# A change to a kernel

A Trainium2 kernel in raw Bass. Each change is traced through the code before it is run; then its result is given, and at the end why.

## The inputs

From the reference program:

~~~python
D_MODEL = 1024
BATCH = 1
SEQ = 2048
DEPTH = 1
HEAD_DIM = 64
ATTN_WIDTH = D_MODEL // 2
N_HEADS = ATTN_WIDTH // HEAD_DIM
N_KV_HEADS = 2
KV_GROUP = N_HEADS // N_KV_HEADS
KV_WIDTH = N_KV_HEADS * HEAD_DIM
WINDOW = 128
ATTN_BLOCK = 128
ROPE_THETA = 10000.0
NEG_INF = -1e30
LRU_WIDTH = D_MODEL - ATTN_WIDTH
LRU_BLOCKS = 8
LRU_BLOCK_DIM = LRU_WIDTH // LRU_BLOCKS
CONV_WIDTH = 4
LRU_C = 8.0
MIX_WIDTH = ATTN_WIDTH + LRU_WIDTH
IN_WIDTH = ATTN_WIDTH + 2 * KV_WIDTH + 2 * LRU_WIDTH
N_EXPERTS = 64
TOP_K = 8
N_GROUPS = 8
TOPK_GROUPS = 4
D_EXPERT = D_MODEL // 4
ROUTED_SCALE = 2.5
MOE_BLOCK = 128
ALPHA = (2.0 * DEPTH) ** 0.25
BETA = (8.0 * DEPTH) ** -0.25
NORM_EPS = 1e-5
kernel_name = "hymba_swa_rglru_moe_deepnorm"
_drawn_inputs = setup_inputs
def setup_inputs(seed: int = 0) -> dict:
    key = jax.random.key(seed)
    ks = jax.random.split(key, 32)
    L = DEPTH
    f32 = jnp.float32
    def nrm(k, shape, scale):
        return jax.random.normal(k, shape, f32) * scale
    u = jax.random.uniform(ks[8], (L, LRU_WIDTH), f32, minval=0.9, maxval=0.999)
    s = u ** (1.0 / LRU_C)
    lam = jnp.log(s) - jnp.log1p(-s)
    return {
        "x": nrm(ks[0], (BATCH, SEQ, D_MODEL), 1.0),
        "w_in": nrm(ks[1], (L, D_MODEL, IN_WIDTH), D_MODEL ** -0.5),
        "conv_w": nrm(ks[2], (L, CONV_WIDTH, LRU_WIDTH), CONV_WIDTH ** -0.5),
        "conv_b": nrm(ks[3], (L, LRU_WIDTH), 0.02),
        "w_rg": nrm(ks[4], (L, LRU_BLOCKS, LRU_BLOCK_DIM, LRU_BLOCK_DIM), LRU_BLOCK_DIM ** -0.5),
        "b_rg": nrm(ks[5], (L, LRU_WIDTH), 0.02),
        "w_ig": nrm(ks[6], (L, LRU_BLOCKS, LRU_BLOCK_DIM, LRU_BLOCK_DIM), LRU_BLOCK_DIM ** -0.5),
        "b_ig": nrm(ks[7], (L, LRU_WIDTH), 0.02),
        "lam": lam,
        "sinks": nrm(ks[9], (L, N_HEADS), 0.5),
        "g_attn": 1.0 + nrm(ks[10], (L, ATTN_WIDTH), 0.02),
        "g_lru": 1.0 + nrm(ks[11], (L, LRU_WIDTH), 0.02),
        "w_out": nrm(ks[12], (L, MIX_WIDTH, D_MODEL), MIX_WIDTH ** -0.5 * BETA),
        "ln1_g": 1.0 + nrm(ks[13], (L, D_MODEL), 0.02),
        "ln1_b": nrm(ks[14], (L, D_MODEL), 0.02),
        "w_router": nrm(ks[15], (L, D_MODEL, N_EXPERTS), D_MODEL ** -0.5),
        "e_bias": nrm(ks[16], (L, N_EXPERTS), 0.01),
        "w_gate": nrm(ks[17], (L, N_EXPERTS, D_MODEL, D_EXPERT), D_MODEL ** -0.5),
        "w_up": nrm(ks[18], (L, N_EXPERTS, D_MODEL, D_EXPERT), D_MODEL ** -0.5),
        "w_down": nrm(ks[19], (L, N_EXPERTS, D_EXPERT, D_MODEL), D_EXPERT ** -0.5 * BETA),
        "ws_gate": nrm(ks[20], (L, D_MODEL, D_EXPERT), D_MODEL ** -0.5),
        "ws_up": nrm(ks[21], (L, D_MODEL, D_EXPERT), D_MODEL ** -0.5),
        "ws_down": nrm(ks[22], (L, D_EXPERT, D_MODEL), D_EXPERT ** -0.5 * BETA),
        "ln2_g": 1.0 + nrm(ks[23], (L, D_MODEL), 0.02),
        "ln2_b": nrm(ks[24], (L, D_MODEL), 0.02),
    }
def setup_inputs(seed=0):
    import zlib
    import numpy as np
    out = dict(_drawn_inputs(seed))
    spreads = {}
    factors = {'b_rg': 4.924, 'b_ig': 4.215, 'sinks': 4.88, 'ln2_g': 2.912, 'ln2_b': 2.849}
    for name, (base, spread) in spreads.items():
        noise = np.random.default_rng([zlib.crc32(name.encode()), seed]).standard_normal(out[name].shape)
        drawn = base * np.exp(spread * noise) if base else spread * noise
        out[name] = __import__('jax').numpy.asarray(drawn.astype(out[name].dtype))
    for name, factor in factors.items():
        out[name] = (out[name] * factor).astype(out[name].dtype)
    return out
~~~

## The kernel

This version passes the check below. Parts that the changes do not touch are left out, as marked.

~~~python
from contextlib import ExitStack
import numpy as np
import concourse.bass as bass
from concourse import mybir
P = 128
D = 1024
SEQ = 2048
TILES = SEQ // P
KC = D // P
HD = 64
HEADS = 8
KVH = 2
ATT = 512
LRU = 512
LC = LRU // P
TAPS = 4
IN_W = 1792
Q_COL, KV_COL, XR_COL, YG_COL = 0, 512, 768, 1280
GROUP = 4
GT = GROUP * P
GROUPS = TILES // GROUP
EXPERTS = 64
TOP_K = 8
EGROUPS = 8
EG_SIZE = EXPERTS // EGROUPS
TOPK_GROUPS = 4
FE = 256
ROUTED_SCALE = 2.5
BLOCKS = SEQ * TOP_K // P + EXPERTS
QUADS = 4
QP = P // QUADS
PIECE = (D + EXPERTS) // QUADS
WIDE = PIECE + EXPERTS // QUADS
ROWS = SEQ + P
ALPHA = 2.0 ** 0.25
EPS = 1e-5
NEG = -1e30
LRU_C = 8.0
W_SLOTS = 2
# ... lines 40 to 45 stand in the diff
WORDS = BLOCKS + AHEAD
NEXT_BIT, RANK_BIT, FIRST_BIT = 6, 12, 19
F = mybir.dt.float32
FR = mybir.dt.float32r
I32 = mybir.dt.int32
U32 = mybir.dt.uint32
ALU = mybir.AluOpType
ACT = mybir.ActivationFunctionType
AX = mybir.AxisListType
def carry_wait(eng, passed):
    eng.sem_inc(passed, 1)
class Bank:
    def __init__(self, ctx, nc, name, shape, sem):
        self.tile = ctx.enter_context(nc.psum_tensor(name, shape, F))
        self.full = sem(name + "_full")
# ... lines 61 to 73 left out
def bcast(ap, axis, n):
    pairs = [list(x) for x in ap.ap]
    pairs.insert(axis, [0, n])
    return bass.AP(tensor=ap.tensor, offset=ap.offset, ap=pairs)
def wo_view(raw_gu):
    return raw_gu[:].rearrange("p s k n -> p (s k n)").rearrange("p (k n) -> p k n", n=D)
def mixed_view(raw_d, n):
    return raw_d[:, 0, n, :].rearrange("p (k n) -> p k n", k=KC)
def mixer(nc, x, w_in, conv_w, conv_b, w_rg, b_rg, w_ig, b_ig, lam, sinks, g_attn, g_lru,
          ident, ident_h, cos_h, sin_h, mask_h, maskf_h, split_d, mixed, ssa, ssl,
          w_out, raw_gu, raw_d, wo_hi, wo_lo, shared, early):
    wo_in, wohi_s, wolo_s, mixed_in = early
    spent = []
    with ExitStack() as ctx:
        def sb(name, shape, dt=F):
            return ctx.enter_context(nc.sbuf_tensor(name, shape, dt))
        def sem(name):
            spent.append(nc.alloc_semaphore(name=name))
# ... lines 92 to 104 left out
        rows = sb("rows", [(TAPS + 5) * LC, P])
# ... lines 106 to 109 left out
        sp = sb("sp", [P, 8, LC])
# ... lines 111 to 120 left out
        V = sb("V", [P, GROUP + 1, P])
# ... lines 122 to 125 left out
        mx, nm, ds, es, den, dtot, rden = (small[:, i, :] for i in range(7))
# ... lines 127 to 141 left out
        T = {name: Use(psT[k % 2]) for k, name in enumerate(names)}
# ... lines 143 to 169 left out
        def raw_pieces(b):
            c = b % LC
            if b < LC:
                return [(slice(4 * h, 4 * h + 4), raw_xr[h](slice(0, 4), c)) for h in range(2)]
            if c < 2:
                return [(slice(0, KC), raw_yg01[:, :, c * P:(c + 1) * P])]
            return [(slice(4 * h, 4 * h + 4), raw_yg23[h][:, :, (c - 2) * P:(c - 1) * P]) for h in range(2)]
# ... lines 177 to 227 left out
        def _(sp_):
# ... lines 229 to 245 left out
            def load_wo(q):
                dst = wo_view(raw_gu)[:, 2 * q:2 * q + 2, :]
                if q >= 2:
                    sp_.dma_start(dst, w_out[0, 2 * q * P:(2 * q + 2) * P, :].rearrange("(k p) n -> p k n", p=P)).then_inc(wo_in[q], 16)
                    return
                for j in range(KVH):
                    rows = w_out[0, j * ATT // KVH:(j + 1) * ATT // KVH, :].rearrange("(c d) n -> d c n", d=HD)
                    sp_.dma_start(dst[j * HD:(j + 1) * HD], rows[:, 2 * q:2 * q + 2, :]).then_inc(wo_in[q], 16)
# ... lines 254 to 261 left out
            for h, t_ in enumerate((RG, IG)):
# ... lines 263 to 317 left out
            for n in range(2):
                sp_.dma_start(mixed_view(raw_d, n), mixed[n]).then_inc(mixed_in[n], 16)
# ... lines 320 to 363 left out
        def _(act):
            with nc.allow_non_contiguous_dma("small constants"):
                act.dma_start(lamc, lam[0].rearrange("(c p) -> p c", p=P)).then_inc(ident_lam_in, 16)
                act.dma_start(rows[0:TAPS * LC, :], conv_w[0].rearrange("k (c p) -> (k c) p", p=P)).then_inc(rows_in, 16)
                for i, v in ((0, conv_b), (1, b_rg), (2, b_ig), (4, g_lru)):
                    at = (TAPS + i) * LC
                    act.dma_start(rows[at:at + LC, :], v[0].rearrange("(c p) -> c p", p=P)).then_inc(rows_in, 16)
                at = (TAPS + 3) * LC
                for j in range(KVH):
                    act.dma_start(rows[at:at + LC, j * HD:(j + 1) * HD],
# ... lines 374 to 411 left out
            def sigmoid(name, dst, bias, c, g):
# ... lines 413 to 418 left out
                nc.scalar.activation(dst[:, c, :], u.tile[:], ACT.Sigmoid, bias=bias[:, c:c + 1]).then_inc(u.bank.done, 1)
# ... lines 420 to 454 left out
            def exps(i):
                act.wait_ge(ds_s, i + 1)
                nc.scalar.activation(es, ds, ACT.Exp)
# ... lines 458 to 553 left out
            for c in range(KC):
                act.wait_ge(wo_in[c // 2], 32 if c < 4 else 16)
                nc.scalar.activation(wo_hi[:, c, :], wo_view(raw_gu)[:, c, :], ACT.Copy).then_inc(wohi_s, 1)
            square_o(TILES - 1)
        @block.vector
        def _(dve):
            def low_x(t, g):
                u = T["x", t, g]
                dve.wait_ge(xhi_s, GROUP * g + t + 1)
                at = slice(t * P, (t + 1) * P)
                nc.vector.tensor_tensor(xT[1][:, :, at], u.tile[:], xT[0][:, :, at], ALU.subtract).then_inc(u.bank.done, 1)
# ... lines 565 to 569 left out
            def low_qkv():
                for n in range(4):
                    raw, cols = (raw_q, slice(0, KV_COL)) if n < 2 else (raw_kv, slice(KV_COL, XR_COL))
                    ks = slice(4 * (n % 2), 4 * (n % 2) + 4)
# ... lines 574 to 626 left out
            def gate(c, g):
# ... lines 628 to 633 left out
            def rope_part(part, i):
# ... lines 635 to 645 left out
                last = nc.vector.tensor_tensor(r1[:, :, 1, :], v[:, :, 0, :], s1, ALU.mult)
                if part:
                    if i % GROUP == GROUP - 1:
                        nc.vector.tensor_copy(V[:, 0, :], u.tile[:, P:2 * P])
                    last = nc.vector.tensor_copy(V[:, i % GROUP + 1, :], u.tile[:, P:2 * P])
                last.then_inc(u.bank.done, 1)
# ... lines 652 to 668 left out
            def scores_max(i):
# ... lines 670 to 677 left out
                nc.vector.tensor_tensor(ds, nm, nsink[:], ALU.subtract).then_inc(ds_s, 1)
# ... lines 679 to 709 left out
            for g in range(GROUPS):
# ... lines 711 to 779 left out
                if g < GROUPS - 1:
                    for c in range(LC):
                        gate(c, g)
            scan(GROUPS - 1, range(2, LC))
            divide(TILES - 1)
            for c in range(LC):
                gate(c, GROUPS - 1)
# ... lines 787 to 791 left out
            for c in range(WO_EARLY):
                dve.wait_ge(wohi_s, c + 1)
                nc.vector.tensor_tensor(wo_lo[:, c, :], wo_view(raw_gu)[:, c, :], wo_hi[:, c, :],
# ... lines 795 to 797 left out
        def _(pe):
# ... lines 799 to 825 left out
            def qkv(i):
                t = i % GROUP
                for name, col, n, pieces in (("q", Q_COL, ATT, 2), ("kv", KV_COL, 2 * P, 4)):
# ... lines 829 to 832 left out
                    for p, (w, x_, k) in enumerate(passes):
# ... lines 834 to 924 left out
            def turn_rows():
# ... lines 926 to 929 left out
                nc.tensor.transpose(u.tile[:, 0, 0:n], rows[:], ident[0:n, 0:n]).then_inc(u.bank.full, 1)
# ... lines 931 to 967 left out
class Step:
    def __init__(self, turn, k):
        self.n, self.turn, self.slot = turn * 2 + k, turn + k // 2, k % 2
    def next(self):
        return Step(self.turn, 1) if self.slot == 0 else Step(self.turn, 2)
    def wait(self, eng, sem, behind=0, per=1, of=None):
        eng.wait_ge(sem, (self.n + 1 - behind) * per + ((of - per) if of else 0))
# ... lines 975 to 977 left out
    def wait_slot(self, eng, sems, behind=0, per=1):
        eng.wait_ge(sems[self.slot], (self.turn + 1 - behind) * per)
def nothing(s):
    pass
def two_deep(eng, steps, head, tail):
# ... lines 983 to 995 left out
    last = steps // 2 - 1
    both(Step(last, 1), Step(last, 0))
    for f in tails:
        f(Step(last, 1))
def loads_ahead(eng, steps, load, store, last_store=None):
    load(Step(0, 0))
    with eng.Fori(0, steps // 2 - 2) as i:
        for k in range(2):
            load(Step(i, k + 1))
            store(Step(i, k))
    turn = steps // 2 - 2
    load(Step(turn, 1))
    for n in range(4):
        (store if n < 2 or last_store is None else last_store)(Step(turn, n))
def output_and_route(nc, passed, x, w_out, ln1_g, ln1_b, w_router, e_bias, ident, before_h, mixed, ssa, ssl,
                     htab, hT_d, mask, cum, raw_gu, raw_d, wo_hi, wo_lo, early, prefetch, row_out, hT_out, wt_out, acc, kept_out, spent, ahead, load_consts):
    wohi_s, wolo_s, mixed_in = early[1:]
    s_hi, s_lo, psG, psA, shared_in, hi_s, lo_s, first_in, gu_s = ahead
# ... lines 1014 to 1016 left out
    with ExitStack() as ctx:
        def sb(name, shape, dt=F):
            return ctx.enter_context(nc.sbuf_tensor(name, shape, dt))
        def ps(name, shape):
            return ctx.enter_context(nc.psum_tensor(name, shape, F))
        def sem(name):
            used_up.append(nc.alloc_semaphore(name=name))
            return used_up[-1]
        wo = wo_view(raw_gu)
        wr = sb("wrouter", [P, KC, EXPERTS])
        before = sb("before", [P, EGROUPS, EGROUPS])
# ... lines 1028 to 1033 left out
        mT = [mixed_view(raw_d, i) for i in range(2)]
# ... lines 1035 to 1166 left out
        def _(act):
# ... lines 1168 to 1191 left out
            def split_high(c):
                if c == 0:
                    act.wait_ge(shared_in, 16 * 3)
                nc.scalar.activation(s_hi[:, 2 * c:2 * c + 2, :], raw_gu[:, 1, 2 * c:2 * c + 2, :], ACT.Copy).then_inc(hi_s, 1)
# ... lines 1196 to 1218 left out
        def _(dve):
# ... lines 1220 to 1261 left out
            def group_scores(r):
# ... lines 1263 to 1267 left out
                for i in range(w):
                    at = slice(i * EGROUPS, (i + 1) * EGROUPS)
                    last = nc.vector.tensor_tensor(sel[:, at, :, :], bcast(s[:, at, :], 2, 2), bcast(b, 2, 2), ALU.add)
                link(last)
                first = sel[:, 0:G, 0, :]
                partner = bass.AP(tensor=first.tensor, offset=first.offset + 1,
# ... lines 1274 to 1285 left out
            def allowed(r):
# ... lines 1287 to 1292 left out
                for i in range(w):
                    last = nc.vector.max(top[:, i, :], msel[:, i, :])
                link(last)
                for i in range(w):
                    last = nc.vector.match_replace(out=rep[:, i, :], in_to_replace=top[:, i, :], in_values=msel[:, i, :],
                                                   imm_value=4 * NEG)
                link(last)
# ... lines 1300 to 1312 left out
            def split_low(c):
                dve.wait_ge(hi_s, c + 1)
                nc.vector.tensor_tensor(s_lo[:, 2 * c:2 * c + 2, :], raw_gu[:, 1, 2 * c:2 * c + 2, :], s_hi[:, 2 * c:2 * c + 2, :],
# ... lines 1316 to 1356 left out
        def _(pe):
            passes = ((mT_hi, wo_hi), (mT_hi, wo_lo), (mT_lo, wo_hi))
            def half(n, acc, k0, hf):
                for part, (left, right) in enumerate(passes):
# ... lines 1361 to 1375 left out
            def first_tile():
                pe.wait_ge(mhi_s, 1)
                for part, (left, right) in enumerate(passes):
# ... lines 1379 to 1433 left out
def gather_pieces(nc, htab, to, at, done):
    for g in range(QUADS):
        nc.gpsimd.indirect_dma_start(out=to[:, g, 0:PIECE], out_offset=None, in_=htab.rearrange("r a w -> (r a) w"),
                                     in_offset=bass.IndirectOffsetOnAxis(ap=at[:, g:g + 1], axis=0)).then_inc(done, 16)
def place_and_share(nc, ident, consts, place_in, mask, cum, dpf, dbf, table, n_turns, idx, pidx, tails_s, xg, gi, gi_s, x_in,
                    shared_in, raw_gu, raw_d, htab, hT_d, acc, prefetch_first, prefetch_second, row_out, hT_out, wt_out, kept_out, acc_out, spent, ahead, first_weights):
    s_hi, s_lo, psG, psO, _, _, _, _, gu_s = ahead
    trif, iota, token, blockno = consts
    hT, hT_hi, hT_lo, away, split, guhi_s, gulo_s, loaded = first_weights
# ... lines 1443 to 1445 left out
    with ExitStack() as ctx:
        def sb(name, shape, dt=F):
            return ctx.enter_context(nc.sbuf_tensor(name, shape, dt))
        def ps(name, shape):
            return ctx.enter_context(nc.psum_tensor(name, shape, F))
        def sem(name):
            return ctx.enter_context(nc.semaphore(name))
# ... lines 1453 to 1480 left out
        be = sb("be", [P, 4, 2])
# ... lines 1482 to 1526 left out
        d_pieces = [(raw_d[:, 1, c, :], s_d[:, 0, c, :], s_d[:, 1, c, :]) for c in range(FE // P)]
        PIECES = len(d_pieces)
        block = ctx.enter_context(nc.Block())
        halves = (slice(0, KC // 2), slice(KC // 2, KC))
# ... lines 1531 to 1593 left out
        def _(act):
# ... lines 1595 to 1610 left out
            def places(n):
                if compared(n):
                    act.wait_ge(away_s, n // 3 + 1)
                else:
# ... lines 1615 to 1619 left out
                    for k in range(TOP_K):
                        last = nc.scalar.activation(away[n % 2][:, k, :], iota[:, 0:P], ACT.Abs, scale=-1.0, bias=dpf[:, n, k:k + 1])
                    last.then_inc(abs_s, 1)
# ... lines 1623 to 1628 left out
                    nc.scalar.activation(OP[n % RING][:], away[n % 2][:], ACT.Relu, scale=token[:, TILES + n:TILES + n + 1],
                                         bias=token[:, n:n + 1]).then_inc(hotp_s, 1)
            high(2)
            for k in range(2):
                act.wait_ge(wt_out[k], 16 * TILES // 2)
            silu(0)
            for raw, hi, lo in d_pieces:
                nc.scalar.activation(hi, raw, ACT.Copy).then_inc(shared_hi_s, 1)
            for n in range(EARLY):
                if n + 1 < EARLY:
                    silu(n + 1)
                high_HT(n)
                if n + 3 < EARLY:
                    high(n + 3)
# ... lines 1643 to 1650 stand in the diff
                for t in dispatched(n):
                    places(t)
                if n == EARLY - 3:
                    for t in dispatched(n + 1):
                        places(t)
        @block.vector
        def _(dve):
            done = [0]
            def link(ins):
                done[0] += 1
                ins.then_inc(seq, 1)
                dve.wait_ge(seq, done[0])
            def low(n):
                dve.wait_ge(hThi_s, n - DONE + 1)
# ... lines 1665 to 1693 left out
            def positions():
# ... lines 1695 to 1698 left out
                for n in range(TILES):
                    last = nc.vector.max(d8[:, n, :], dm[:, n, :])
                link(last)
# ... lines 1702 to 1716 left out
            def indices():
# ... lines 1718 to 1724 left out
                for a in range(QUADS):
                    for g in range(QUADS):
                        last = nc.vector.tensor_scalar(pidx[a * QP:(a + 1) * QP, :, g], idx[g * QP:(g + 1) * QP, :], float(QUADS), float(a),
                                                       ALU.mult, ALU.add)
                last.then_inc(idx_s, 1)
# ... lines 1730 to 1745 left out
            def codes():
# ... lines 1747 to 1749 left out
                at = be[:, 0, :]
                for q, bit in ((1, RANK_BIT), (2, NEXT_BIT)):
                    link(nc.vector.scalar_tensor_tensor(out=be[:, 0, :], in0=be[:, q, :], scalar=float(1 << bit), in1=at,
                                                        op0=ALU.mult, op1=ALU.add))
                nc.vector.scalar_tensor_tensor(out=code[:], in0=be[:, 3, :], scalar=float(1 << FIRST_BIT), in1=at,
# ... lines 1755 to 1762 left out
            def split_low(pieces, first):
                for n, (raw, hi, lo) in enumerate(pieces):
# ... lines 1765 to 1786 left out
            for n in range(EARLY):
# ... lines 1788 to 1796 left out
                if n == EARLY - 2:
                    indices()
                    dve.wait_ge(guhi_s, 1)
                    nc.vector.tensor_tensor(split[:, 1, halves[0], :], raw_gu[:, 0, halves[0], :], split[:, 0, halves[0], :],
# ... lines 1801 to 1814 left out
        def _(pe):
            pe.wait_ge(cast_s, 3)
            nc.tensor.matmul(psC[:, 0:EXPERTS], ones[:], cumb[:, TILES, :], start=True, stop=True).then_inc(count_s, 1)
            def row_ranks():
                pe.wait_ge(tri_s, 1)
                for hf in range(2):
                    t8 = slice(hf * 8, hf * 8 + 8)
# ... lines 1822 to 1855 left out
            def down(n):
# ... lines 1857 to 1862 left out
                for hf in range(2):
                    for part, (left, right) in enumerate(((HT_hi, 0), (HT_hi, 1), (HT_lo, 0))):
# ... lines 1865 to 1874 left out
            row_ranks()
            turn_H(0)
            gate_up(2, (0, 1, 2))
            down(0)
            for n in range(1, EARLY):
                turn_H(n)
                if n + 2 < EARLY:
                    gate_up(n + 2, (0,))
                    down(n)
                    gate_up(n + 2, (1, 2))
                for t in dispatched(n):
                    dispatch(t)
                if n == EARLY - 2:
                    nc.tensor.matmul(psD[:, 0:BLOCKS], zr[:, 0:P], zr[:], start=False, stop=True, skip_group_check=True).then_inc(disp_s, 1)
# ... lines 1889 to 1898 stand in the diff
        def sb(name, shape, dt=F):
            return ctx.enter_context(nc.sbuf_tensor(name, shape, dt))
        def ps(name, shape):
            return ctx.enter_context(nc.psum_tensor(name, shape, F))
        def sem(name):
            return ctx.enter_context(nc.semaphore(name))
        HALF = KC // 2
        gu_hi, gu_lo = gu[:, :, 0], gu[:, :, 1]
        sb("gap5", [P, 112])
        d_hi = sb("d_hi", [P, 2, FE // P, D], FR)
        d_lo = sb("d_lo", [P, 2, FE // P, D], FR)
        xT_hi = [sb(f"xT_hi{i}", [P, KC, P], FR) for i in range(2)]
        xT_lo = [sb(f"xT_lo{i}", [P, KC, P], FR) for i in range(2)]
        xF = [sb(f"xF{i}", [P, KC + 1, P]) for i in range(2)]
# ... lines 1913 to 1921 left out
        gate_in, up_in, down_in = loaded
# ... lines 1923 to 1940 left out
        def load(eng, ap, high):
            _, v = nc.values_load_multi_w_load_instructions(
                ap, engines=[eng.engine], min_val=0, max_val=high,
                skip_runtime_bounds_check_because="the tables hold block counts and expert numbers clamped on the chip")
# ... lines 1945 to 1947 left out
        class Entry:
# ... lines 1949 to 1957 left out
            def slot(self):
# ... lines 1959 to 1961 left out
        def entries(eng, first, n):
            ap = table[0:1, first:first + n] if isinstance(first, int) else table[0:1, bass.ds(first, n)]
            return [Entry(v) for v in load(eng, ap, (1 << FIRST_BIT + 1) - 1)]
        GU_SPLITS = 2
        def parts(raw, slot):
            def piece(t, at, k):
                return t[:, bass.ds(at, 1) if not isinstance(at, int) else slice(at, at + 1), k, :].rearrange("p a k n -> p (a k) n")
            for t, hi, lo, k in ((wgu, gu_hi, gu_lo, slice(0, HALF)), (wgu, gu_hi, gu_lo, slice(HALF, KC)),
                                 (wd, d_hi, d_lo, slice(0, FE // P))):
                yield piece(t, raw, k), piece(hi, slot, k), piece(lo, slot, k)
        def when_first(eng, entry, body):
            with eng.If(entry.first() > 0):
                body()
            with eng.Else():
                eng.sem_inc(passed, 1)
        def steps(i):
            for n in range(TURN):
                s = Step(i * (TURN // 2) + n // 2, n % 2)
                yield n, s, n % 2
        def turns(eng, body):
            nt = eng.value_load(n_turns[0:1, 0:1], min_val=0, max_val=BLOCKS // TURN)
            with eng.Fori(0, BLOCKS // TURN // BUNCH) as j:
                with eng.If(j * BUNCH < nt):
                    with eng.Fori(0, BUNCH) as q:
                        i = j * BUNCH + q
                        with eng.If(i < nt):
                            body(i)
                        with eng.Else():
                            eng.sem_inc(passed, 1)
                with eng.Else():
                    eng.sem_inc(passed, 1)
            return nt
        @block.sync
        def _(sp):
            with sp.Fori(0, EXPERTS // W_SLOTS - 1) as i:
# ... lines 1997 to 2002 stand in the diff
                            sp.wait_ge(dlo_s, before)
# ... lines 2004 to 2013 stand in the diff
                carry_wait(sp, passed)
# ... lines 2015 to 2022 stand in the diff
                pool.wait_ge(turned_s, b - 1)
                nc.gpsimd.tensor_copy(gi[b % 2][:], pidx[:, b, :]).then_inc(gi_s, 1)
                pool.wait_ge(gi_s, b + 1)
                gather_pieces(nc, htab, xg[b % 2], gi[b % 2], x_in[b % 2])
            for k in range(2):
                pool.wait_ge(acc_out[k], 16 * EARLY // 2)
            def body(i):
                for n, s, k in steps(i):
                    pool.wait_ge(next_gi_s, s.n + 1)
                    carry_wait(pool, passed)
                    gather_pieces(nc, htab, xg[k], gi[k], x_in[k])
                    s.wait(pool, si_s)
                    s.wait(pool, y_s)
                    pool.wait_ge(added[1 - k], (s.turn + k) * 16)
                    carry_wait(pool, passed)
                    nc.gpsimd.indirect_dma_start(out=acc, out_offset=bass.IndirectOffsetOnAxis(ap=si[k][:, 0:1], axis=0),
# ... lines 2039 to 2042 left out
            carry_wait(pool, passed)
        @block.scalar
        def _(act):
            def high_x(nth, slot):
                act.wait_ge(turned_s, nth)
                nc.scalar.activation(xT_hi[slot][:], xF[slot][:, 0:KC, :], ACT.Copy).then_inc(xhi_s, 1)
            def gather_index(b, slot):
                act.wait_ge(turned_s, b - 1)
                carry_wait(act, passed)
                nc.scalar.activation(gi[slot][:], pidx[:, bass.ds(b, 1), :].rearrange("p a g -> p (a g)"), ACT.Copy).then_inc(next_gi_s, 1)
            def scatter_index(s, k):
                act.wait_ge(added[k], s.turn * 16)
                carry_wait(act, passed)
                nc.scalar.activation(si[k][:], idx[:, bass.ds(s.n, 1)], ACT.Copy).then_inc(si_s, 1)
            def high(src, dst, done):
# ... lines 2058 to 2077 stand in the diff
                    high(src, hi, dhi_s)
            def silu(nth, slot, products):
                act.wait_ge(gu_s, nth)
                if products is not None:
                    act.wait_ge(H_s, products)
                nc.scalar.activation(sg[:], psG[slot][:, 0:FE], ACT.Silu).then_inc(silu_s, 1)
            high(*pieces[2][0:2], dhi_s)
            when_first(act, block0, lambda: split_gate_up(block0, None))
            silu(1, 0, None)
            high_x(2, 1)
            when_first(act, block0, lambda: split_down(block0, None))
            when_first(act, block1, lambda: split_gate_up(block1, 1))
            def body(i):
                nexts = entries(act, i * TURN + 1, TURN + 1)
                for n, s, k in steps(i):
# ... lines 2093 to 2104 left out
        def _(dve):
            def turn_x(slot, gathered, ahead):
                dve.wait_ge(x_in[slot], gathered * 16 * QUADS)
                if ahead is not None:
                    dve.wait_ge(wturn_s, ahead)
                    dve.wait_ge(xhi_s, ahead)
                carry_wait(dve, passed)
                nc.vector.transpose(xF[slot][:, 0:KC, :].rearrange("p c (g j) -> p c g j", g=QUADS),
                                    xg[slot][:, :, 0:D // QUADS].rearrange("p g (i c) -> p c g i", c=KC))
                nc.vector.transpose(xF[slot][:, KC, :].rearrange("p (g j) -> p g j", g=QUADS),
                                    xg[slot][:, :, D // QUADS:WIDE]).then_inc(turned_s, 1)
            def low_x(nth, slot):
                dve.wait_ge(xhi_s, nth)
                nc.vector.tensor_tensor(xT_lo[slot][:], xF[slot][:, 0:KC, :], xT_hi[slot][:], ALU.subtract).then_inc(xlo_s, 1)
            def low(n, src, hi, dst):
                nc.vector.tensor_tensor(dst, src, hi, ALU.subtract).then_inc(dlo_s if n == 2 else gulo_s, 1)
            block0, block1 = entries(dve, 0, 2)
            pieces = list(parts(0, 1))
            def split_first(n):
                dve.wait_ge(*((dhi_s, 1) if n == 2 else (guhi_s, n + 1)))
                carry_wait(dve, passed)
                low(n, *pieces[n])
            def split(entry, n):
                raw = within(entry.next() & 1, 0, 1)
                src, hi, lo = list(parts(raw, 1 - entry.slot()))[n]
# ... lines 2130 to 2133 left out
                carry_wait(dve, passed)
                low(n, src, hi, lo)
            def pair_weight(entry, nth, slot):
                dve.wait_ge(wturn_s, nth)
                carry_wait(dve, passed)
                nc.vector.tensor_copy(pairw[slot][:], psW[:, bass.ds(entry.column(), 1)]).then_inc(pairw_s, 1)
            def product(nth, slot):
# ... lines 2141 to 2144 left out
                nc.vector.scalar_tensor_tensor(out=H[slot][:], in0=psG[slot][:, FE:2 * FE], scalar=pairw[slot][:],
# ... lines 2146 to 2179 left out
        def _(pe):
            def turn_weights(nth, slot):
# ... lines 2182 to 2184 left out
                carry_wait(pe, passed)
                nc.tensor.transpose(psW[:], xF[slot][:, KC, :], ident[:]).then_inc(wturn_s, 1)
            def gate_up_high(nth, slot, entry):
# ... lines 2188 to 2191 left out
                w = entry.slot()
                carry_wait(pe, passed)
                for n, right in enumerate((gu_hi, gu_lo)):
                    for c in range(KC):
                        nc.tensor.matmul(psG[slot][:], xT_hi[slot][:, c, :],
                                         right[:, bass.ds(w, 1), c, :].rearrange("p a n -> p (a n)"),
                                         start=(n == 0 and c == 0), stop=False)
            def gate_up_low(nth, slot, entry):
                pe.wait_ge(xlo_s, nth)
                w = entry.slot()
                carry_wait(pe, passed)
                for c in range(KC):
                    m = nc.tensor.matmul(psG[slot][:], xT_lo[slot][:, c, :],
                                         gu_hi[:, bass.ds(w, 1), c, :].rearrange("p a n -> p (a n)"),
                                         start=False, stop=(c == KC - 1))
                m.then_inc(gu_s, 1)
            def turn_H(slot):
                for c in range(2):
                    m = nc.tensor.transpose(psH[:, c * P:(c + 1) * P], H[slot][:, c * P:(c + 1) * P], ident[:])
# ... lines 2211 to 2219 left out
            def body(i):
                words = entries(pe, i * TURN, TURN + 2)
                for n, s, k in steps(i):
                    w, r = words[n].slot(), words[n].rank()
# ... lines 2224 to 2226 left out
                    carry_wait(pe, passed)
                    s.wait(pe, HThi_s)
                    carry_wait(pe, passed)
                    for h in range(2):
                        for part, (left, right) in enumerate(((HT_hi, d_hi), (HT_hi, d_lo), (HT_lo, d_hi))):
                            if h == 0 and part == 2:
                                s.wait(pe, HTlo_s)
                                carry_wait(pe, passed)
                            for c in range(2):
                                m = nc.tensor.matmul(psY[:, h, :], left[:, c, :],
                                                     right[:, bass.ds(w, 1), c, h * 512:(h + 1) * 512].rearrange("p a n -> p (a n)"),
# ... lines 2238 to 2242 left out
                    carry_wait(pe, passed)
# ... lines 2244 to 2247 left out
def late_view(raw_gu, raw_d, i):
    if i < 4:
        return raw_gu[:, 1, 2 * i:2 * i + 2, :].rearrange("p a b -> p (a b)").rearrange("p (k n) -> p k n", k=KC)
    return raw_d[:, 1, i - 4, :].rearrange("p (k n) -> p k n", k=KC)
def share_and_norm(nc, passed, ident, ln2_g, ln2_b, hT_d, acc, out, raw_gu, raw_d, shared_in, hT_in, n_turns, added):
    LATE = TILES - EARLY
    with ExitStack() as ctx:
        def sb(name, shape, dt=F):
            return ctx.enter_context(nc.sbuf_tensor(name, shape, dt))
        def ps(name, shape):
            return ctx.enter_context(nc.psum_tensor(name, shape, F))
        def sem(name):
            return ctx.enter_context(nc.semaphore(name))
        s_gu = sb("s_gu6", [P, 2, KC, 2 * FE], FR)
        s_d = sb("s_d6", [P, 2, FE // P, D], FR)
        hT = [late_view(raw_gu, raw_d, i) for i in range(HT_AHEAD)]
# ... lines 2264 to 2316 left out
        gu_pieces = [(raw_gu[:, 0, 2 * c:2 * c + 2, :], s_gu[:, 0, 2 * c:2 * c + 2, :], s_gu[:, 1, 2 * c:2 * c + 2, :]) for c in range(KC // 2)]
        d_pieces = [(raw_d[:, 0, c, :], s_d[:, 0, c, :], s_d[:, 1, c, :]) for c in range(FE // P)]
# ... lines 2319 to 2334 left out
        def _(sp):
# ... lines 2336 to 2347 left out
            for k in range(2):
                sp.wait_ge(added[k], nt * (16 * TURN // 2))
                carry_wait(sp, passed)
# ... lines 2351 to 2362 left out
        def _(pool):
# ... lines 2364 to 2373 left out
            def at(t):
                return slice(t, t + 1)
            def factors(t):
                link(nc.gpsimd.tensor_tensor(rstd[:, at(t)], ve[:, at(t)], nhalf[:], ALU.pow))
                nc.gpsimd.tensor_tensor(nmr[:, at(t)], nmean[:, at(t)], rstd[:, at(t)], ALU.mult).then_inc(factor_s, 1)
            def own_factors(t):
                pool.wait_ge(stat_s, 3 * own.index(t) + 3)
                nc.gpsimd.tensor_scalar(nmean[:, at(t)], mv[:, t, 0:1], -1.0, None, ALU.mult)
                link(nc.gpsimd.tensor_scalar(ve[:, at(t)], mv[:, t, 1:2], EPS, None, ALU.add))
                factors(t)
            def mean(t):
                pool.wait_ge(total_s, other.index(t) + 1)
                nc.gpsimd.tensor_scalar(nmean[:, at(t)], total[:, at(t)], -1.0 / D, None, ALU.mult).then_inc(nmean_s, 1)
            def other_factors(t):
                pool.wait_ge(square_s, other.index(t) + 1)
                pool.wait_ge(nmean_s, other.index(t) + 1)
                link(nc.gpsimd.tensor_scalar(ve[:, at(t)], square[:, at(t)], 1.0 / D, EPS, ALU.mult, ALU.add))
                factors(t)
            def last_factor(t):
                pool.wait_ge(stat_s, 3 * own.index(t) + 3)
                link(nc.gpsimd.tensor_scalar(ve[:, at(t)], mv[:, t, 1:2], EPS, None, ALU.add))
                nc.gpsimd.tensor_tensor(rstd[:, at(t)], ve[:, at(t)], nhalf[:], ALU.pow).then_inc(last_s, 1)
# ... lines 2396 to 2471 left out
        def _(dve):
            def split_low(pieces, first):
                for n, (raw, hi, lo) in enumerate(pieces):
# ... lines 2475 to 2552 left out
        def _(pe):
# ... lines 2554 to 2581 left out
            def down(n):
# ... lines 2583 to 2588 left out
                for hf in range(2):
                    for part, (left, right) in enumerate(((HT_hi, 0), (HT_hi, 1), (HT_lo, 0))):
# ... lines 2591 to 2599 left out
            for n in range(EARLY, TILES):
# ... lines 2601 to 2603 left out
                down(n)
                if n + 2 < TILES:
                    gate_up(n + 2, (1, 2))
def decoder_layer(nc, x, w_in, conv_w, conv_b, w_rg, b_rg, w_ig, b_ig, lam, sinks, g_attn, g_lru, w_out,
                  ln1_g, ln1_b, w_router, e_bias, w_gate, w_up, w_down, ws_gate, ws_up, ws_down, ln2_g, ln2_b,
# ... lines 2609 to 2614 left out
    with ExitStack() as ctx:
        def sb(name, shape, dt=F):
            return ctx.enter_context(nc.sbuf_tensor(name, shape, dt))
# ... lines 2618 to 2623 left out
        passed = ctx.enter_context(nc.semaphore("passed"))
        with ExitStack() as under:
            def sbu(name, shape, dt, side):
                return under.enter_context(nc.sbuf_tensor(name, shape, dt, side=side))
# ... lines 2628 to 2630 left out
            sbu("gap_right", [P, 96], F, "right")
            A = sbu("A", [P, LC, GT], F, "right")
            wqkv_lo = sbu("wqkv_lo", [P, KC, XR_COL], FR, "right")
            xT = [sbu(f"xT_{n}", [P, KC, GT], FR, "right") for n in ("hi", "lo")]
        shared = ([wqkv_hi, wqkv_lo], wring, xT, IG, A)
        with ExitStack() as under:
            raw_gu_lo = sbu("raw_gu_lo", [P, W_SLOTS, KC, 2 * FE], FR, "left")
        raw_gu = sb("raw_gu", [P, W_SLOTS, KC, 2 * FE])
        raw_d = sb("raw_d", [P, W_SLOTS, FE // P, D])
        early = ([ctx.enter_context(nc.semaphore(f"wo_in{i}")) for i in range(KC // 2)],
                 ctx.enter_context(nc.semaphore("wohi_s")), ctx.enter_context(nc.semaphore("wolo_s")),
                 [ctx.enter_context(nc.semaphore(f"mixed_in{i}")) for i in range(2)])
        out_weights = ExitStack()
        out_weights.enter_context(nc.sbuf_tensor("gap_wo", [P, 96], F, side="right"))
        wo_hi, wo_lo = (out_weights.enter_context(nc.sbuf_tensor(n, [P, KC, D], FR, side="right")) for n in ("wo_hi", "wo_lo"))
        spent = mixer(nc, x, w_in, conv_w, conv_b, w_rg, b_rg, w_ig, b_ig, lam, sinks, g_attn, g_lru,
              ident, ident_h, cos_h, sin_h, mask_h, maskf_h, split_d, mixed, ssa, ssl,
              w_out, raw_gu, raw_d, wo_hi, wo_lo, shared, early)
        loaded = [ctx.enter_context(nc.semaphore(n)) for n in ("gate_in", "up_in", "down_in")]
        shared_in = ctx.enter_context(nc.semaphore("shared_in"))
        hT_in = [ctx.enter_context(nc.semaphore(f"hT6_in{i}")) for i in range(HT_AHEAD)]
        kept_out = [ctx.enter_context(nc.semaphore(f"kept_out{i}")) for i in range(2)]
        added = [ctx.enter_context(nc.semaphore(f"added{i}")) for i in range(2)]
        row_out = [ctx.enter_context(nc.semaphore(f"row_out{i}")) for i in range(2)]
        hT_out = [ctx.enter_context(nc.semaphore(f"hT_out{i}")) for i in range(2)]
        wt_out = [ctx.enter_context(nc.semaphore(f"wt_out{i}")) for i in range(2)]
        shared_hi_s = ctx.enter_context(nc.semaphore("ahead_hi_s"))
        shared_lo_s = ctx.enter_context(nc.semaphore("ahead_lo_s"))
        first_in = [ctx.enter_context(nc.semaphore(f"first_in{i}")) for i in range(2)]
        shared_gu_s = ctx.enter_context(nc.semaphore("shared_gu_s"))
        def prefetch_shared(eng):
            load_expert(eng, *(w.unsqueeze(1) for w in (ws_gate, ws_up, ws_down)), 0, 1, raw_gu, raw_d, [shared_in] * 3)
        def prefetch_shared_again(eng):
            load_expert(eng, *(w.unsqueeze(1) for w in (ws_gate, ws_up, ws_down)), 0, 0, raw_gu, raw_d, [shared_in] * 3)
        def prefetch_hT(eng):
# ... lines 2666 to 2676 stand in the diff
            def sbr(name, shape):
                return routing.enter_context(nc.sbuf_tensor(name, shape, F))
            s_hi = routing.enter_context(nc.sbuf_tensor("s_hi", [P, KC, 2 * FE], FR))
            mask = sbr("mask", [P, TILES, EXPERTS])
            cum = sbr("cum", [P, TILES + 1, EXPERTS])
            dpf = sbr("dpf", [P, TILES, TOP_K])
            dbf = sbr("dbf", [P, TILES, TOP_K])
            consts = (sbr("trif", [P, P]), sbr("iota", [P, BLOCKS]), sbr("token", [P, 2 * TILES]), sbr("blockno", [P, 2]))
            psG0 = routing.enter_context(nc.psum_tensor("psG0", [P, 2 * FE], F))
            psO = routing.enter_context(nc.psum_tensor("psO", [P, 2, 512], F))
            ahead = (s_hi, raw_gu_lo[:, 1], [psG0[:], psO[:, 0, :]], psO, shared_in, shared_hi_s, shared_lo_s, first_in, shared_gu_s)
            def load_consts(eng):
                trif, iota, token, blockno = consts
                eng.dma_start(trif[:], tri_h[:, 0, :]).then_inc(place_in, 16)
# ... lines 2691 to 2694 left out
            spent = output_and_route(nc, passed, x, w_out, ln1_g, ln1_b, w_router, e_bias, ident, before_h, mixed,
                             ssa[:], ssl[:], htab, hT_d, mask, cum, raw_gu, raw_d, wo_hi, wo_lo, early, prefetch_shared,
                             row_out, hT_out, wt_out, acc, kept_out, spent, ahead, load_consts)
# ... lines 2698 to 2700 left out
            pidx = gathered.enter_context(nc.sbuf_tensor("pidx", [P, WORDS, QUADS], I32, side="right"))
            gathered.enter_context(nc.sbuf_tensor("gap_gu", [P, 64], F, side="right"))
            tails_s = gathered.enter_context(nc.semaphore("tails_s"))
            gi_s = gathered.enter_context(nc.semaphore("gi_s"))
            x_in = [gathered.enter_context(nc.semaphore(f"xg_in{i}")) for i in range(2)]
# ... lines 2706 to 2713 left out
            first_split.enter_context(nc.sbuf_tensor("held_half", [P, 2, KC, 2 * FE], FR, side="right"))
            guhi_s = gathered.enter_context(nc.semaphore("guhi_s"))
            gulo_s = gathered.enter_context(nc.semaphore("gulo_s"))
            acc_out = [gathered.enter_context(nc.semaphore(f"acc_out{i}")) for i in range(2)]
            place_and_share(nc, ident, consts, place_in, mask, cum, dpf, dbf, table, n_turns, idx, pidx, tails_s, xg, gi, gi_s, x_in,
                            shared_in, raw_gu, raw_d, htab, hT_d, acc, prefetch_first, prefetch_second, row_out, hT_out, wt_out, kept_out, acc_out, spent, ahead,
                            (hT4, hT4_hi, hT4_lo, away4, gu[:, 1], guhi_s, gulo_s, loaded))
        first_split.close()
        gathered.enter_context(nc.sbuf_tensor("held_whole", [P, 2, 2, KC, 2 * FE], FR, side="right"))
        y = [sb(f"y5_{i}", [P, D]) for i in range(2)]
        si = [sb(f"si{i}", [P, 1], I32) for i in range(2)]
        experts(nc, passed, w_gate, w_up, w_down, ident, htab, acc, table, n_turns, idx, pidx, tails_s, xg, gi, gi_s, x_in, acc_out, gu, guhi_s, gulo_s, raw_gu, raw_d,
                loaded, y, si, added,
                prefetch_shared_again, prefetch_hT)
        gathered.close()
        share_and_norm(nc, passed, ident, ln2_g, ln2_b, hT_d, acc, out, raw_gu, raw_d, shared_in, hT_in, n_turns, added)
# ... lines 2730 to 2749 left out
_INS = ["x", "w_in", "conv_w", "conv_b", "w_rg", "b_rg", "w_ig", "b_ig", "lam", "sinks", "g_attn", "g_lru", "w_out",
        "ln1_g", "ln1_b", "w_router", "e_bias", "w_gate", "w_up", "w_down", "ws_gate", "ws_up", "ws_down",
        "ln2_g", "ln2_b"]
_OUTS = [((1, SEQ, D), "float32")]
def kernel(**inputs):
# ... lines 2755 to 2761 left out
    for name in _INS + list(consts):
        a = _np.ascontiguousarray(inputs[name] if name in inputs else consts[name])
        arrays[f"in_{name}_dram"] = a
        args.append(nc.dram_tensor(f"in_{name}_dram", a.shape, _mybir.dt.from_np(a.dtype), kind="ExternalInput").ap())
    for i, (shape, dtype) in enumerate(_OUTS):
        dt = _mybir.dt.from_np(_np.dtype(dtype))
        args.append(nc.dram_tensor(f"out_{i}_dram", shape, dt, kind="ExternalOutput").ap())
# ... lines 2769 to 2772 left out
~~~

## The check

Each version is built for the chip and then run in the instruction-level simulator with its race detector on. The run must end, and the outputs must be finite and agree with the reference within bounds. A version can fail by a data race, a semaphore race, a deadlock, NaN or inf, wrong values, a read of memory that it has not written, or a refusal by the build. The simulator fills memory that was never written with NaN and refuses most reads of bytes that still belong to an earlier tile. The race detector takes semaphore waits and drains, with what follows from them, as order. Queue order serves between TensorE's matmuls and transposes, except in the row-tile case below; on another engine it does not order a compute instruction's write after an earlier compute instruction's read, whatever the distance. It also counts as data races, when nothing orders them, two engines on one PSUM bank and 32-partition quadrant, reads included; two matmuls from different row tiles of one tiling mode into one bank and quadrant; and two Pool instructions in which different Q7 cores both read or both write the same 16 partitions, the cores being counted from each operand's start partition. A wait on an engine's compute instruction covers its earlier compute instructions. Most reads of SBUF or PSUM bytes last written under another tensor's name are refused, padding included.

## Change 1, to the kernel above

~~~diff
--- before.py
+++ after.py
@@ -40,6 +40,7 @@
 AHEAD = 4
 EARLY = 8
 HT_AHEAD = 6
+GU_PARTS, D_PARTS = 4, 2
 TURN = 2
 BUNCH = 8
 WO_EARLY = 2
@@ -1643,8 +1644,8 @@
                 if n == EARLY - 2:
                     act.wait_ge(gu_s, EARLY)
                     act.wait_ge(disp_s, TILES)
-                    act.wait_ge(loaded[0], 16)
-                    act.wait_ge(loaded[1], 16)
+                    act.wait_ge(loaded[0], 16 * GU_PARTS)
+                    act.wait_ge(loaded[1], 16 * GU_PARTS)
                     for at in halves:
                         nc.scalar.activation(split[:, 0, at, :], raw_gu[:, 0, at, :], ACT.Copy).then_inc(guhi_s, 1)
                     continue
@@ -1889,10 +1890,21 @@
                     table_row()
                 if n + 2 >= EARLY:
                     down(n)
-def load_expert(eng, w_gate, w_up, w_down, expert, slot, wgu, wd, loaded, by_run=False):
-    for w, sm, dst in zip((w_gate, w_up, w_down), loaded, (wgu[:, slot, :, 0:FE], wgu[:, slot, :, FE:], wd[:, slot])):
-        rows = "(p k) n -> p k n" if by_run and w is not w_down else "(k p) n -> p k n"
-        eng.dma_start(dst, w[0, expert].rearrange(rows, p=P)).then_inc(sm, 16)
+def weight_parts(w, dst, down, by_run=False):
+    n = D_PARTS if down else GU_PARTS
+    each = (FE // P if down else KC) // n
+    rows = w.rearrange("a (p k) n -> p (a k) n" if by_run and not down else "a (k p) n -> p (a k) n", p=P)
+    for q in range(n):
+        at = slice(q * each, (q + 1) * each)
+        yield dst[:, at, :], rows[:, at, :]
+def load_expert(eng, w_gate, w_up, w_down, expert, slot, wgu, wd, loaded, in_parts=False):
+    gate, up = wgu[:, slot, :, 0:FE], wgu[:, slot, :, FE:]
+    for w, sm, dst in zip((w_gate, w_up, w_down), loaded, (gate, up, wd[:, slot])):
+        if in_parts:
+            for to, rows in weight_parts(w[0, expert:expert + 1], dst, w is w_down, by_run=True):
+                eng.dma_start(to, rows).then_inc(sm, 16)
+        else:
+            eng.dma_start(dst, w[0, expert].rearrange("(k p) n -> p k n", p=P)).then_inc(sm, 16)
 def experts(nc, passed, w_gate, w_up, w_down, ident, htab, acc, table, n_turns, idx, pidx, tails_s, xg, gi, gi_s, x_in, acc_out, gu, guhi_s, gulo_s, wgu, wd, loaded, y, si, added,
             prefetch_shared, prefetch_hT):
     with ExitStack() as ctx:
@@ -1997,6 +2009,7 @@
                 for s in range(W_SLOTS):
                     e = i * W_SLOTS + W_SLOTS + s
                     before = sp.value_load(table[0:1, bass.ds(e + WORDS, 1)], min_val=0, max_val=EXPERTS)
+                    ahead = (down_in, D_PARTS, e, 0)
                     for w, sm, dst in ((w_gate, gate_in, wgu[:, s, :, 0:FE]), (w_up, up_in, wgu[:, s, :, FE:]),
                                        (w_down, down_in, wd[:, s])):
                         if sm is down_in:
@@ -2004,10 +2017,13 @@
                         else:
                             sp.wait_ge(gulo_s, 2 * before)
                         carry_wait(sp, passed)
-                        sp.wait_ge(sm, e * 16)
-                        carry_wait(sp, passed)
-                        rows = "a (k p) n -> p (a k) n" if sm is down_in else "a (p k) n -> p (a k) n"
-                        sp.dma_start(dst, w[0, bass.ds(e, 1)].rearrange(rows, p=P)).then_inc(sm, 16)
+                        n = D_PARTS if sm is down_in else GU_PARTS
+                        for q, (to, rows) in enumerate(weight_parts(w[0, bass.ds(e, 1)], dst, sm is down_in, by_run=True)):
+                            last, of, loads, part = ahead
+                            sp.wait_ge(last, loads * (16 * of) + 16 * (part - 1))
+                            carry_wait(sp, passed)
+                            sp.dma_start(to, rows).then_inc(sm, 16)
+                            ahead = (sm, n, e, q + 1)
             for s, prefetch in enumerate((prefetch_shared, prefetch_hT)):
                 before = sp.value_load(table[0:1, WORDS + EXPERTS + s:WORDS + EXPERTS + s + 1], min_val=0, max_val=EXPERTS)
                 sp.wait_ge(dlo_s, before)
@@ -2015,8 +2031,8 @@
                 sp.wait_ge(gulo_s, 2 * before)
                 carry_wait(sp, passed)
                 prefetch(sp)
-            for sm in (gate_in, up_in, down_in):
-                sp.wait_ge(sm, 16 * EXPERTS)
+            for sm, parts_ in ((gate_in, GU_PARTS), (up_in, GU_PARTS), (down_in, D_PARTS)):
+                sp.wait_ge(sm, 16 * parts_ * EXPERTS)
         @block.gpsimd
         def _(pool):
             for b in range(2, AHEAD):
@@ -2058,20 +2074,20 @@
                 carry_wait(act, passed)
                 nc.scalar.activation(dst, src, ACT.Copy).then_inc(done, 1)
             block0, block1 = entries(act, 0, 2)
-            act.wait_ge(down_in, 16)
+            act.wait_ge(down_in, 16 * D_PARTS)
             pieces = list(parts(0, 1))
             high_x(1, 0)
             def split_gate_up(entry, before):
                 e = entry.next()
-                act.wait_ge(gate_in, e * 16 + 16)
-                act.wait_ge(up_in, e * 16 + 16)
+                act.wait_ge(gate_in, (e + 1) * (16 * GU_PARTS))
+                act.wait_ge(up_in, (e + 1) * (16 * GU_PARTS))
                 if before is not None:
                     act.wait_ge(gu_s, before)
                 for src, hi, lo in list(parts(within(e & 1, 0, 1), 1 - entry.slot()))[0:2]:
                     high(src, hi, guhi_s)
             def split_down(entry, before):
                 e = entry.next()
-                act.wait_ge(down_in, e * 16 + 16)
+                act.wait_ge(down_in, (e + 1) * (16 * D_PARTS))
                 if before is not None:
                     act.wait_ge(yps_s[1], before)
                 for src, hi, lo in list(parts(within(e & 1, 0, 1), 1 - entry.slot()))[2:]:
@@ -2666,11 +2682,11 @@
             for i in range(HT_AHEAD):
                 eng.dma_start(late_view(raw_gu, raw_d, i), hT_d[EARLY + i]).then_inc(hT_in[i], 16)
         def prefetch_first(eng):
-            load_expert(eng, w_gate, w_up, w_down, 0, 0, raw_gu, raw_d, loaded, by_run=True)
+            load_expert(eng, w_gate, w_up, w_down, 0, 0, raw_gu, raw_d, loaded, in_parts=True)
         def prefetch_second(eng):
-            for sm in loaded:
-                eng.wait_ge(sm, 16)
-            load_expert(eng, w_gate, w_up, w_down, 1, 1, raw_gu, raw_d, loaded, by_run=True)
+            for sm, n in zip(loaded, (GU_PARTS, GU_PARTS, D_PARTS)):
+                eng.wait_ge(sm, 16 * n)
+            load_expert(eng, w_gate, w_up, w_down, 1, 1, raw_gu, raw_d, loaded, in_parts=True)
         place_in = ctx.enter_context(nc.semaphore("place_in"))
         gathered = ExitStack()
         with ExitStack() as routing:
~~~

### Trace

1. Inventory, in diff order.
- Constants: `GU_PARTS, D_PARTS = 4, 2`.
- Place phase, Activation: waits on `loaded[0]`, `loaded[1]` go from 16 to 64 before `raw_gu[:, 0]` is split.
- `weight_parts` is new: it yields (destination, source) pairs of 2 k-chunks for gate/up and 1 for down. `load_expert` uses it when `in_parts`.
- Experts, SP loop: each weight becomes 4, 4 and 2 DMAs into `wgu[:, s]` and `wd[:, s]`. The wait `sp.wait_ge(sm, e * 16)` is removed, and a wait taken from the tuple `ahead` is added.
- SP end: totals become 64·64, 64·64 and 32·64.
- Experts, Activation: `down_in` 32 first, then `(e + 1) * 64` for gate and up, `(e + 1) * 32` for down.
- `prefetch_first` and `prefetch_second` load in parts; the second waits for 64, 64, 32.

2. Are the part shapes right? `KC // GU_PARTS` = 2, so q = 0..3 covers chunks 0:2, 2:4, 4:6, 6:8. `FE // P` = 2 and `D_PARTS` = 2, so down has chunks 0:1 and 1:2. Destination `[P, 2, 256]` equals source `rows[:, at, :]`, `[128, 2, 256]`; for down both are `[128, 1, 1024]`. The parts are disjoint and together cover what one DMA covered.

3. Does the row layout stay the same? Gate and up use `(p k)`, chosen by `by_run and not down`, and down uses `(k p)`. Both loop and prefetch pass `by_run=True`, matching the removed loop patterns. In `load_expert`, `w is w_down` compares the object that was put in the zip, so it is true only for down. The shared weights take the `else` branch with `(k p)`, as they did with `by_run=False`. Values are unaffected.

4. Are the source operands acceptable? The loop slice `w[0, bass.ds(e, 1)]` with `"a (p k) n -> p (a k) n"` is the removed pattern, then sliced statically in dim 1. The prefetch form `w[0, expert:expert + 1]` is the static counterpart. Dim 0 of the SBUF side steps one partition. Nothing here suggests a refusal.

5. Do the totals reach their thresholds? Expert 0 gives `gate_in` 4·16 = 64, and `up_in` 64, `down_in` 32. `prefetch_second` waits for exactly these, then makes them 128, 128, 64. The loop covers e = 2..63, giving 4096, 4096, 2048 at the end, equal to the final waits. The place-phase wait of 64 is met by expert 0 alone, since expert 1's increments are issued only after 64 has been seen. No deadlock follows from the counts.

6. What does the `ahead` wait ask on the first trip, i = 0, s = 0, e = 2? `ahead = (down_in, 2, 2, 0)`, so the first part of gate waits for `down_in` ≥ 2·32 − 16 = 48. Before it comes `sp.wait_ge(gulo_s, 2 * before)`, which concerns the splitting of slot 0's earlier occupant. At this point `prefetch_second` has issued two DMAs for expert 1's down weights, both incrementing `down_in` from 32, with no wait between them. The value 48 can be reached by the first part, by the second, or by a mixture of their per-engine +1s.

7. Does queue order decide which increment meets it? Both DMAs come from the same prefetch call into one queue. The DMA page of the Trainium skill states that completion is not FIFO per issuing engine. It adds that two DMAs in flight on one semaphore can satisfy a wait for the earlier one through the later one's engine completions. So queue order alone does not identify the increments that satisfy 48.

8. Middle of the same expert. Gate q = 0 is issued with `ahead` then `(gate_in, 4, 2, 1)`. Gate q = 1 waits for 2·64 + 0 = 128, after q = 0 is already in flight on `gate_in`. Is expert 1's gate load known to be complete before q = 0? The removed `sp.wait_ge(sm, e * 16)` was the line that said so for each semaphore. The new first wait names only `down_in`, and `gulo_s` names the older slot. Thus no wait on `gate_in` for expert 1's load stands before q = 0.

9. Gate q = 2 waits for 64·2 + 16 = 144 with parts 0 and 1 of expert 2 both unfinished; q = 3 waits for 160 with parts 1 and 2 possibly in flight. Up q = 0 waits for `gate_in` ≥ 176 and leaves gate part 3 open. Down q = 0 waits for `up_in` ≥ 176 likewise. For e = 3 the first wait is `down_in` ≥ 80 with both down parts of expert 2 possibly in flight. The same shapes recur through e = 63, where the first wait is `down_in` ≥ 2000.

10. Is this only pacing, with no consumer affected? Activation waits in `split_gate_up` for `gate_in` ≥ `(e + 1) * 64`. For its e = 2 that is 192, and expert 3's gate part 0, issued without a wait for expert 2's gate part 3, can supply some of them while that part is still landing. The read of `raw_gu` slot 0 then lacks a proper order too. A data hazard thus stems from the same ambiguous counting; the semaphore fault is met on the wait itself, before any read.

11. Does a later line close it? `carry_wait(sp, passed)` only increments `passed` after a wait and adds no condition on the loads. The final SP waits are full totals and sound, but stand after the loop. In the passing form each weight's semaphore had no unfinished load when the next was issued.

12. The slot's overwriting: `gulo_s` and `dlo_s` waits still precede all parts of each weight, since they stand outside the inner part loop. The DMA destinations do not overwrite unread raw bytes on account of those waits. No NaN or space issue arises, as no buffer is added.

13. Weighing. Shapes, layouts and totals hold. The partial waits, beginning likely with `down_in` ≥ 48 at e = 2, can be met by different DMAs' increments on every schedule that a happens-before checker considers. The possible data race in step 10 derives from the same cause and comes later. The forecast is a semaphore race report.

Verdict before the run: it fails with a semaphore race (chance of passing: 10 in 100).

### Result

The version failed with a semaphore race.

~~~text
SemaphoreRace: SP (I-8325) waits for semaphore $172 gate_in >= 144, which can be met by SP (I-8312) (incremented it to 144) and also by SP (I-8321) (incremented it to 160): on hardware the wait may pass after either.
~~~

## Trying a fix

Step 9 found it: I-8325 is gate part 2's wait for 144 at e = 2; I-8312 and I-8321 are parts 0 and 1. Step 8 names the removed wait. Each part must await its own semaphore's whole issued count, which cures the `down_in` and `up_in` waits too.

~~~diff
--- before.py
+++ after.py
@@ -2010,5 +2010,4 @@
                     e = i * W_SLOTS + W_SLOTS + s
                     before = sp.value_load(table[0:1, bass.ds(e + WORDS, 1)], min_val=0, max_val=EXPERTS)
-                    ahead = (down_in, D_PARTS, e, 0)
                     for w, sm, dst in ((w_gate, gate_in, wgu[:, s, :, 0:FE]), (w_up, up_in, wgu[:, s, :, FE:]),
                                        (w_down, down_in, wd[:, s])):
@@ -2020,9 +2019,7 @@
                         n = D_PARTS if sm is down_in else GU_PARTS
                         for q, (to, rows) in enumerate(weight_parts(w[0, bass.ds(e, 1)], dst, sm is down_in, by_run=True)):
-                            last, of, loads, part = ahead
-                            sp.wait_ge(last, loads * (16 * of) + 16 * (part - 1))
+                            sp.wait_ge(sm, e * (16 * n) + 16 * q)
                             carry_wait(sp, passed)
                             sp.dma_start(to, rows).then_inc(sm, 16)
-                            ahead = (sm, n, e, q + 1)
             for s, prefetch in enumerate((prefetch_shared, prefetch_hT)):
                 before = sp.value_load(table[0:1, WORDS + EXPERTS + s:WORDS + EXPERTS + s + 1], min_val=0, max_val=EXPERTS)
~~~

Every loop wait now counts all increments issued on its semaphore: 128, 144, 160, 176 for gate at e = 2. Later increments follow that wait, so Activation's 128 and 64 are unambiguous too. Gate, up and down may still overlap on separate semaphores. Slot waits, totals, instruction count and space hold. The remaining risk is a fault the early stop hid, such as the larger counts, up to 4096, or the sliced prefetch sources; it seems small. Chance of passing: 88 in 100.

The patched version passed the check.

The check now reports neither that race nor a fault behind it; the patched version was not run on a chip. The wait is cured, with more order than the loads need: in the loop two parts of one weight no longer overlap, so the look-ahead of one part in `ahead` is given up within a weight. Its pacing from one weight to the next mostly stays: a weight's last part is issued only after the part before it has landed, and the next weight's first part is issued after that. Only the wait for `down_in` ≥ 48 on entry to the loop has no counterpart. The parts stay. "Each part must await" is too strong: separate semaphores for neighbouring parts would also serve.

## Why change 1 failed

For a wait for at least a count, an increment that it did not count is safe when ordered after the wait or after the increments it counted. A part issued before the wait, and not held back until the older part has landed, is ordered after neither. The Trainium skill's DMA page agrees: a wait can pass on a later DMA's engine completions. Before the change, `sp.wait_ge(sm, e * 16)` asked for every earlier load on the same semaphore before the next was issued.

On a chip the named wait only paces further loads into other bytes. But the failing loop does not wait for expert 2's gate part 3 before it issues expert 3's part 0, so expert 3's part 0 could help meet Activation's 192 for expert 2 too early. That harm is possible, not run.

The trace in hindsight. The forecast was right, and step 9 decided it. Step 13 puts `down_in` ≥ 48 first, but the message names the later wait of step 9. SP reaches the waits for 48 and for the 128 of step 8 before that one, and the message names neither; "on every schedule" is unsupported. Step 10's data hazard was not reported. The patched version closes it: expert 2's first gate part now waits for `gate_in` ≥ 128, and each later first part for its own full count.

To carry over. When one DMA is cut into parts and a wait is meant to leave the newest part in flight, check that the newer part increments a different semaphore or is ordered after the increments awaited; otherwise a partial count on the shared semaphore does not say which part landed.
